# A change to a kernel

A Trainium2 kernel in Tile. Each change is traced through the code before it is run; then its result is given, and at the end why.

## The inputs

From the reference program:

~~~python
D_MODEL = 1024
BATCH = 1
SEQ = 1024
DEPTH = 1
N_META = 16
POOL_WIDTH = D_MODEL // 2
POOL_WINDOWS = (2, 4, 8, 16)
POOL_GROUP = POOL_WIDTH // len(POOL_WINDOWS)
N_HEADS = 8
HEAD_DIM = 64
ATTN_WIDTH = N_HEADS * HEAD_DIM
Q_BLOCK = 128
RMS_EPS = 1e-6
IN_SIZES = (POOL_WIDTH, POOL_WIDTH, ATTN_WIDTH, ATTN_WIDTH, ATTN_WIDTH, ATTN_WIDTH, N_HEADS, D_MODEL, D_MODEL)
N_IN = 2 * POOL_WIDTH + 4 * ATTN_WIDTH + N_HEADS + 2 * D_MODEL
kernel_name = "gated_pool_forgetting_attn_hybrid"
_drawn_inputs = setup_inputs
def setup_inputs(seed: int = 0) -> dict:
    key = jax.random.key(seed)
    ks = jax.random.split(key, 12)
    f0 = sum(IN_SIZES[:6])
    x = jax.random.normal(ks[0], (BATCH, SEQ, D_MODEL), jnp.float32)
    meta_tokens = jax.random.normal(ks[1], (N_META, D_MODEL), jnp.float32)
    norm_g = 1.0 + 0.02 * jax.random.normal(ks[2], (DEPTH, D_MODEL), jnp.float32)
    w_in = jax.random.normal(ks[3], (DEPTH, D_MODEL, N_IN), jnp.float32) * D_MODEL ** -0.5
    w_in = w_in.at[:, :, f0:f0 + N_HEADS].multiply(0.1)
    b_forget = (jnp.linspace(1.0, 6.0, N_HEADS, dtype=jnp.float32)[None, :]
                + 0.1 * jax.random.normal(ks[4], (DEPTH, N_HEADS), jnp.float32))
    pool_w = jax.random.normal(ks[5], (DEPTH, len(POOL_WINDOWS), POOL_GROUP, POOL_GROUP), jnp.float32) * POOL_GROUP ** -0.5
    pool_scale = 1.0 + 0.1 * jax.random.normal(ks[6], (DEPTH, POOL_WIDTH), jnp.float32)
    w_up_pool = jax.random.normal(ks[7], (DEPTH, POOL_WIDTH, D_MODEL), jnp.float32) * POOL_WIDTH ** -0.5
    w_up_attn = jax.random.normal(ks[8], (DEPTH, ATTN_WIDTH, D_MODEL), jnp.float32) * ATTN_WIDTH ** -0.5
    w_out = jax.random.normal(ks[9], (DEPTH, D_MODEL, D_MODEL), jnp.float32) * D_MODEL ** -0.5
    final_norm_g = 1.0 + 0.02 * jax.random.normal(ks[10], (D_MODEL,), jnp.float32)
    return {"x": x, "meta_tokens": meta_tokens, "norm_g": norm_g, "w_in": w_in,
            "b_forget": b_forget, "pool_w": pool_w, "pool_scale": pool_scale,
            "w_up_pool": w_up_pool, "w_up_attn": w_up_attn, "w_out": w_out,
            "final_norm_g": final_norm_g}
def setup_inputs(seed=0):
    import zlib
    import numpy as np
    out = dict(_drawn_inputs(seed))
    spreads = {}
    factors = {'meta_tokens': 5.035, 'norm_g': 6.331, 'final_norm_g': 2.922}
    for name, (base, spread) in spreads.items():
        noise = np.random.default_rng([zlib.crc32(name.encode()), seed]).standard_normal(out[name].shape)
        drawn = base * np.exp(spread * noise) if base else spread * noise
        out[name] = __import__('jax').numpy.asarray(drawn.astype(out[name].dtype))
    for name, factor in factors.items():
        out[name] = (out[name] * factor).astype(out[name].dtype)
    return out
~~~

## The kernel

This version passes the check below. Parts that the changes do not touch are left out, as marked.

~~~python
from contextlib import ExitStack
import concourse.bass as bass
import concourse.tile as tile
from concourse import mybir
from concourse._compat import with_exitstack
from concourse.masks import make_identity
F32 = mybir.dt.float32
F32R = mybir.dt.float32r
AF = mybir.ActivationFunctionType
ALU = mybir.AluOpType
AX = mybir.AxisListType
D = 1024
NM = 16
SEQ = 1024
L = NM + SEQ
KO = D // 128
H = 8
EPS = 1e-6
NEG = -1e30
KB = 128
NB = 9
KS = tuple(min(KB * b, L - KB) for b in range(NB))
OWN = L - KB * (NB - 1)
COL_U, COL_Z, COL_Q, COL_K, COL_V, COL_ZA = 0, 512, 1024, 1536, 2048, 2560
COL_F, COL_GP, COL_GA = 3072, 3080, 4104
PIECES = ((0, 384), (384, 768), (768, 1040))
# ... lines 27 to 34 stand in the diff
TAIL = 900.0
FIRST = 2200.0
NPH = 3
LAG = 2
NRC = 2
EVAC = (((0, 1),), ((0,), (1,)))
WARM = (4, 0)
def r32(ap):
    return ap.bitcast(F32)
def mm_ns(n):
    return max(n * 0.4219, 107.0)
@with_exitstack
def tile_hybrid_block(ctx, tc, x, meta, norm_g, w_in, b_forget, pool_w, pool_scale,
# ... lines 48 to 55 left out
    PS = bass.MemoryType.PSUM
# ... lines 57 to 59 left out
    cst = ctx.enter_context(tc.tile_pool(name="cst", bufs=1))
    HX = ExitStack()
    hp = HX.enter_context(tc.tile_pool(name="hp", bufs=1, side="right"))
    fill_up(cst, "lead")
    wp = ctx.enter_context(tc.tile_pool(name="wp", bufs=2))
    gp = ctx.enter_context(tc.tile_pool(name="gp", bufs=13))
    stg = ctx.enter_context(tc.tile_pool(name="stg", bufs=2))
    sm = ctx.enter_context(tc.tile_pool(name="sm", bufs=2))
    fill_up(sm, "rest")
    A = ExitStack()
    ap_ = A.enter_context(tc.tile_pool(name="ap", bufs=1))
# ... lines 71 to 76 stand in the diff
    ctx.enter_context(tc.manual_schedule(engines={mybir.EngineType.PE}))
    ident = at_.tile([128, 128], F32, name="ident")
    make_identity(nc, ident)
    epsp = cst.tile([128, 1], F32, name="epsp")
    nc.vector.memset(epsp, -0.5)
    mask = at_.tile([KB, KB], F32, name="mask")
    nc.vector.memset(mask, 0.0)
    nc.gpsimd.affine_select(out=mask, in_=mask, pattern=[[1, KB]], compare_op=ALU.is_ge, fill=NEG,
                            base=0, channel_multiplier=-1)
    tail = at_.tile([KB, OWN], F32, name="tail")
    nc.vector.memset(tail, 0.0)
    nc.gpsimd.affine_select(out=tail, in_=tail, pattern=[[1, OWN]], compare_op=ALU.is_ge, fill=NEG,
                            base=KB - OWN, channel_multiplier=-1)
    nc.gpsimd.affine_select(out=tail, in_=tail, pattern=[[0, OWN]], compare_op=ALU.is_ge, fill=NEG,
                            base=OWN - KB, channel_multiplier=1)
    own = at_.tile([KB, 1], F32, name="own")
    nc.vector.memset(own, 1.0)
    nc.gpsimd.affine_select(out=own, in_=own, pattern=[[0, 1]], compare_op=ALU.is_ge, fill=0.0,
                            base=OWN - KB, channel_multiplier=1)
    negc = at_.tile([KB, NB, H], F32, name="negc")
# ... lines 97 to 126 left out
    def split_w(srcs, pool=None, tags=("wh", "wl")):
        raw = wp.tile([128, KO, 128], F32, name="raw")
        k0 = 0
        for s in srcs:
            nc.sync.dma_start(raw[:, k0:k0 + s.shape[1], :], s)
            k0 += s.shape[1]
        hi = (pool or wp).tile([128, KO, 128], F32R, name="whi", tag=tags[0])
        lo = (pool or wp).tile([128, KO, 128], F32R, name="wlo", tag=tags[1])
        for k in range(0, KO, 4):
            nc.scalar.activation(hi[:, k:k + 4], raw[:, k:k + 4], AF.Copy)
        for k in range(0, KO, 2):
            ins = nc.gpsimd.tensor_tensor(lo[:, k:k + 2], raw[:, k:k + 2], r32(hi[:, k:k + 2]), op=ALU.subtract)
        los.append(ins)
        return hi, lo
    def w_chunk(col, **kw):
        return split_w([w_in2[:, :, col:col + 128]], **kw)
    def g_mm3(ps, terms):
        seq = [(lh, rh) for lh, ll, rh, rl in terms] + [(lh, rl) for lh, ll, rh, rl in terms] + \
              [(ll, rh) for lh, ll, rh, rl in terms]
        n = ps.shape[-1]
# ... lines 147 to 155 stand in the diff
        for _ in g:
            pass
    gb = [psG.tile([128, 512], F32, name=f"gb{j}") for j in range(2)]
    junk = gp.tile([128, D], F32, name="junk", tag="g")
    def norm_load(i):
        c0 = i * 128
        n = min(128, L - c0)
        xt = ap_.tile([128, D], F32, name="xt", tag="s", bufs=6)
        nc.sync.dma_start(xt[:n], meta if n < 128 else x2[c0:c0 + n, :])
        return xt
# ... lines 166 to 173 left out
    def norm_t(i0, xt, n, parts=(0, 1)):
        c0 = i0 * 128
        if n < 128:
            both = psT.tile([128, KO, n], F32, name="pt")
# ... lines 178 to 185 left out
        for j in parts:
            if (2 * i0 + j) % 3 == 2:
                pt = psG.tile([128, 4, 128], F32, name="pn")
            else:
                pt = psT.tile([128, 4, 128], F32, name="pt")
            for i in range(4):
                nc.tensor.transpose(pt[:, i, :n], xt[:n, (4 * j + i) * 128:(4 * j + i + 1) * 128], ident[:n, :n])
            h_ = hh4[j][:, :, c0:c0 + n]
            nc.scalar.activation(h_, pt[:, :, :n], AF.Copy)
            last = nc.vector.tensor_tensor(hl4[j][:, :, c0:c0 + n], pt[:, :, :n], r32(h_), op=ALU.subtract)
# ... lines 196 to 202 left out
    def alloc_q(p, zero=True):
        for e in range(2):
            QA[p, e] = gp.tile([128, SEQ], F32R, name="qa", tag="g")
            QL[p, e] = gp.tile([128, SEQ], F32R, name="ql", tag="g")
# ... lines 207 to 211 left out
    def keys_of(t0, t1):
        r = [(0, min(t1, SEQ) - t0, t0 + NM)]
        if t1 > SEQ:
            r.append((SEQ - t0, t1 - t0, 0))
        return [(slice(a, b), slice(d, d + b - a)) for a, b, d in r]
    def q_piece(p, w, c0, c1):
        ps = yield from g_proj(w, c0, c1)
# ... lines 219 to 233 left out
    def k_piece(p, w, t0, t1):
        ps = yield from g_proj(w, t0, t1)
        for group in EVAC[p > 0]:
            for e in group:
                a, o = rows(e)
                for c, d in keys_of(t0, t1):
                    nc.scalar.activation(KA[p, e][a, d], ps[a, c], AF.Copy)
            for e in group:
                a, o = rows(e)
                for c, d in keys_of(t0, t1):
                    nc.vector.tensor_tensor(KA[p, e][o, d], ps[a, c], r32(KA[p, e][a, d]), op=ALU.subtract)
    def v_piece(p, w, t0, t1):
        ps = yield from g_proj(w, t0, t1)
        for c, d in keys_of(t0, t1):
            nc.scalar.activation(VT[p][:, d], ps[:, c], AF.Copy)
    def v_alloc(p):
# ... lines 250 to 256 stand in the diff
                nc.tensor.transpose(pt[:, n], VT[p][:, KS[b]:KS[b] + KB], ident)
                n += 1
                yield 109.0
        for e in range(2):
            n = 0
            for b0, b1 in parts:
                pv = pt[:, n:n + b1 - b0]
                n += b1 - b0
                vh = V[p, e][:, b0:b1, e, :]
                nc.scalar.activation(vh, pv[:, :, e, :], AF.Copy)
                nc.vector.tensor_tensor(V[p, e][:, b0:b1, 1 - e, :], pv[:, :, e, :], r32(vh), op=ALU.subtract)
    def f_q(p):
        w = w_chunk(COL_Q + p * 128)
        alloc_q(p)
        for c0, c1 in HALVES:
            yield from q_piece(p, w, c0, c1)
    def f_k(p):
        w = w_chunk(COL_K + p * 128)
        alloc_k(p)
        for c0, c1 in PIECES:
            yield from k_piece(p, w, c0, c1)
    def f_v(p):
# ... lines 279 to 281 left out
        for c0, c1 in PIECES:
            yield from v_piece(p, w, c0, c1)
            if c0:
                yield from v_blocks(p, {384: (1, 3), 768: (3, 6)}[c0])
    spill, stores, evacs = {}, [], []
    def f_raw(key, col):
        w = w_chunk(col)
        dt = dr.tile([128, SEQ], F32, name=f"sp_{key[0]}{key[1]}")
        spill[key] = dt
        for c0, c1 in HALVES:
            ps = yield from g_proj(w, c0, c1)
            st = stg.tile([128, 512], F32, name="st")
            evacs.append(nc.scalar.activation(st, ps, AF.Copy))
            stores.append(nc.sync.dma_start(dt[:, c0:c1], st))
    def f_u(g):
# ... lines 297 to 299 left out
        for c0, c1 in PIECES:
            ps = yield from g_proj(w, c0, c1)
# ... lines 302 to 305 left out
            stores.append(last)
    class Fill:
        def __init__(self):
            self.must, self.free, self.debt, self.now, self.cur, self.last = [], [], 0.0, 0, None, None
        def add(self, name, g, gate=0, apart=False):
            self.must.append((name, g, gate, apart))
        def add_free(self, g):
            self.free.append(("free", g, 0, False))
        def _step(self):
            if self.cur is None:
                m = self.must[0] if self.must else None
                if m and m[2] <= self.now and not (m[3] and self.last != "free" and self.free):
                    self.cur = self.must.pop(0)
                elif self.free:
                    self.cur = self.free.pop(0)
# ... lines 321 to 327 left out
        def pull(self, ns):
            self.debt += ns
            while self.debt > 0:
# ... lines 331 to 335 left out
        def until(self, *names):
            while any(m[0] in names for m in self.must) or (self.cur is not None and self.cur[0] in names):
                assert self._step() is not None
            self.debt = min(self.debt, 0.0)
        def drain(self):
            while self._step() is not None:
                pass
    F = Fill()
    SM = ExitStack()
    SM.enter_context(tc.manual_schedule())
# ... lines 346 to 359 left out
    def load_raw(col, pool=None, tag="raw", parts=1):
        raw = (pool or wp).tile([128, KO, 128], F32, name="raw", tag=tag)
        for k in range(0, KO, KO // parts):
            nc.sync.dma_start(raw[:, k:k + KO // parts], w_in2[:, k:k + KO // parts, col:col + 128])
        return raw
    def split_hi(raw, pool, tag):
        hi = pool.tile([128, KO, 128], F32R, name="whi", tag=tag)
        nc.scalar.activation(hi, raw, AF.Copy)
        return hi
    def split_lo(raw, hi, pool, tag):
        lo = pool.tile([128, KO, 128], F32R, name="wlo", tag=tag)
        nc.gpsimd.tensor_tensor(lo, raw, r32(hi), op=ALU.subtract)
# ... lines 372 to 384 left out
    wq = [wp.tile([128, KO, 128], F32R, name=n, tag=t) for n, t in (("whi", "wh"), ("wlo", "wl"))]
# ... lines 386 to 392 left out
    hk_ = split_hi(rk, wp, "wh")
    wk = split_lo(rk, hk_, wp, "wl")
# ... lines 395 to 398 left out
    for t0, t1 in ((0, 256), (256, 512), (512, 768), (768, L)):
        todo += [("q", t0, min(t1, SEQ)), ("k", t0, t1), ("v", t0, t1)]
    for n, (kind, t0, t1) in enumerate(todo):
        if n + 4 < 8:
            xts[n + 4] = norm_load(n + 4)
        if kind == "q":
            run(q_piece(0, wq, t0, t1))
        elif kind == "k":
            run(k_piece(0, wk, t0, t1))
        else:
            g = v_piece(0, wv, t0, t1)
# ... lines 410 to 421 left out
        if n == 2:
            zero_q(0)
        if n == 4:
            wf = at_.tile([128, KO, H], F32, name="wf", bufs=1)
            nc.sync.dma_start(wf, w_in2[:, :, COL_F:COL_F + H])
        if n == 8:
            wfs = at_.tile([128, KO, 2 * H], F32R, name="wfs", bufs=1)
            nc.vector.tensor_copy(wfs[:, :, :H], wf)
            nc.vector.tensor_tensor(wfs[:, :, H:], wf, r32(wfs[:, :, :H]), op=ALU.subtract)
# ... lines 431 to 436 stand in the diff
    nc.sync.dma_start(psc, pool_scale[0].rearrange("(g c) -> c g", c=128))
    SM.close()
    def gates():
        fT = gp.tile([16, L], F32, name="fT", tag="g")
        tri = gp.tile([KB, 2, KB], F32, name="tri", tag="g")
        nc.gpsimd.memset(tri, 1.0)
        nc.gpsimd.affine_select(out=tri[:, 0, :], in_=tri[:, 0, :], pattern=[[1, KB]], compare_op=ALU.is_ge,
                                fill=0.0, base=0, channel_multiplier=-1)
        for t0, t1 in PIECES:
            ps = pj.tile([128, 512], F32, name="pj")
            for i in range(2 * KO):
                nc.tensor.matmul(ps[:16, :t1 - t0], wfs[:, i % KO, :], (hh if i < KO else hl)[i % KO][:, t0:t1],
                                 start=(i == 0), stop=(i == 2 * KO - 1))
            for c, d in keys_of(t0, t1):
                nc.vector.tensor_copy(fT[:, d], ps[:16, c])
        F.pull(LATENCY)
        pt = psT.tile([128, 512], F32, name="pt")
        for b in range(NB):
            nc.tensor.transpose(pt[:, b * 16:(b + 1) * 16], fT[:, KS[b]:KS[b] + KB], ident[:16, :16])
        fz = sm.tile([KB, 384], F32, name="fz", bufs=1)
        z, lf, u, d, one = [fz[:, n * NB * H:(n + 1) * NB * H].rearrange("p (b h) -> p b h", h=H) for n in range(5)]
        car = at_.tile([KB, NB, H], F32, name="car", bufs=1)
        pv = pt[:, :NB * 16].rearrange("p (b j h) -> p b j h", j=2, h=H)
        bb = bfb[:, None, :].to_broadcast([KB, NB, H])
# ... lines 461 to 477 left out
        F.pull(8 * LATENCY)
        pc = psT.tile([128, 512], F32, name="pt")
        lff = lf.rearrange("p b h -> p (b h)")
        nc.tensor.matmul(pc[:KB, :NB * H], tri[:, 0, :], lff, start=True, stop=True)
        nc.tensor.matmul(pc[:KB, 128:128 + NB * H], tri[:, 1, :], lff, start=True, stop=True)
        nc.vector.memset(car[:, 0, :], 0.0)
        for b in range(1, NB):
            nc.vector.tensor_tensor(car[:, b, :], car[:, b - 1, :], pc[:KB, 128 + (b - 1) * H:128 + b * H], op=ALU.add)
        nc.vector.tensor_tensor(negc, car, pc[:KB, :NB * H].rearrange("p (b h) -> p b h", h=H), op=ALU.add)
        F.pull(LATENCY)
    pw = wp.tile([128, KO, 128], F32, name="raw")[:, :4]
# ... lines 489 to 495 left out
    for p in range(4):
        for n in ("y", "y2"):
            spill[n, p] = dr.tile([128, SEQ], F32, name=f"sp_{n}{p}")
# ... lines 499 to 503 left out
    for j in range(4, 8):
        spill["ga", j] = dr.tile([128, SEQ], F32, name=f"sp_ga{j}")
# ... lines 506 to 510 left out
    def rows_of(t):
        return t.rearrange("(k p) c -> p k c", p=128)
# ... lines 513 to 517 left out
    def add(dst, src):
        d, r = [t.rearrange("r c -> (r c)").rearrange("(p m) -> p m", m=2048) for t in (dst, src)]
        behind(nc.gpsimd.dma_start(d, r, accum_op=ALU.add, max_dma_last_dim=8192), trs[-1])
    trs = []
    def put_h(n):
        put(rows_of(HS[n]), hblock(hh4, n))
        put(rows_of(HS["l" + n]), hblock(hl4, n))
# ... lines 525 to 561 left out
    def gsrc(n, q):
        if n in (2, 3, 5, 6):
            return GSRC[n][:, {"a": 0, "b": 256, "g": 512}[q]:][:, :256]
        return GSRC[n][1] if q == "g" else GSRC[n][0][:, 256 * (q == "b"):][:, :256]
    HSRC = [None, None, HS["B"], HS["A"], HS["C"], HS["X"], HS["22"]]
    class Unit:
        def __init__(self, p, e, half):
            self.p, self.e, self.half = p, e, half
            self.q0 = 512 * half
            self.t0 = NM + self.q0
            self.nb = 5 if half == 0 else NB
            self.kb = [KB] * self.nb
            self.c0 = [max(0, b * KB - self.t0) for b in range(self.nb)]
            self.S, self.P = [], {}
# ... lines 576 to 586 stand in the diff
            ka, qa, ql = KA[p, e], QA[p, e], QL[p, e]
            d1 = max(0, min(512, b * KB + KB - t0))
            own_keys = b == NB - 1
            if b == 0:
                self.m = psT.tile([KB, 512], F32, name="pt")
            m = self.m
            if b % 2 == 0:
# ... lines 594 to 600 stand in the diff
            nb_ = negc[:kb, b, h:h + 1]
            f0 = max(d1, c0)
            if d1 > c0:
                j = t0 + c0 - b * KB
                mk = tail if own_keys else mask[:, j:j + d1 - c0]
                nc.vector.scalar_tensor_tensor(s[:kb, c0:d1], ps[:kb, c0:d1], nb_, mk, op0=ALU.add, op1=ALU.add)
            if f0 < 512:
                nc.scalar.activation(s[:kb, f0:], ps[:kb, f0:], AF.Identity, bias=nb_)
            S0 = self.S[0]
            if b == 0:
                nc.scalar.activation(m, S0, AF.Copy)
            else:
                nc.vector.tensor_tensor(m[:kb, c0:], m[:kb, c0:], s[:kb, c0:], op=ALU.max)
        def maxes(self, extra=0.0, hook=None):
            F.pull(LM1 + extra)
            mt = ap_.tile([KB, 512], F32, name="mt")
# ... lines 617 to 628 left out
            self.pm = psT.tile([128, 512], F32, name="pt")
            nc.vector.transpose(self.pm, mx[:, :, None].to_broadcast([128, 16, 32]))
            F.pull(LM2)
        def soft(self, b):
            kb, c0 = self.kb[b], self.c0[b]
            s = self.S[b]
            if b == 0:
                self.po = psO.tile([128, 512], F32, name="po")
                self.acc = ap_.tile([KB, 512], F32, name="acc", bufs=2)
            nc.vector.tensor_tensor(s[:kb, c0:], s[:kb, c0:], self.pm[:kb, c0:], op=ALU.subtract)
            exps.append(nc.scalar.activation(s[:kb, c0:], s[:kb, c0:], AF.Exp))
            ph = ap_.tile([128, 512], F32R, name="ph", bufs=NPH)
            pl = ap_.tile([128, 512], F32R, name="pl", bufs=NPH)
            nc.scalar.activation(ph[:kb, c0:], s[:kb, c0:], AF.Copy)
            dves.append(nc.vector.tensor_tensor(pl[:kb, c0:], s[:kb, c0:], r32(ph[:kb, c0:]), op=ALU.subtract))
            self.P[b] = (ph, pl)
            acc, S0 = self.acc, self.S[0]
            if b == 1:
                if c0:
                    nc.gpsimd.tensor_copy(acc[:, :c0], S0[:, :c0])
                accs.append(nc.gpsimd.tensor_tensor(acc[:, c0:], S0[:, c0:], s[:, c0:], op=ALU.add))
            elif b > 1:
                accs.append(nc.gpsimd.tensor_tensor(acc[:kb, c0:], acc[:kb, c0:], s[:kb, c0:], op=ALU.add))
            if b >= LAG:
                self.av(b - LAG)
        def av(self, b):
            kb, c0 = self.kb[b], self.c0[b]
            v = V[self.p, self.e][:kb, b].rearrange("p j d -> p (j d)")
            for i, r in enumerate(self.P.pop(b)):
# ... lines 658 to 671 left out
    def merged(a, c):
        out_ = []
        for lst in (a, c):
            tot = sum(s[0] for s in lst) or 1
            acc = 0.0
            for s in lst:
                out_.append(((acc + 0.5 * s[0]) / tot, s))
                acc += s[0]
        for _, (w, dve, pe, f) in sorted(out_, key=lambda t: t[0]):
            f()
            F.pull(max(0.0, PACE * dve - pe))
    cols = {"gp": COL_GP, "ga": COL_GA, "za": COL_ZA, "zp": COL_Z}
    raws = [(n, j) for n, c in (("gp", 8), ("ga", 4)) for j in range(c)]
    for g in (3, 2, 1, 0):
        F.add_free(f_u(g))
    for key in raws:
        F.add_free(f_raw(key, cols[key[0]] + 128 * key[1]))
# ... lines 689 to 695 stand in the diff
    gates()
    run(v_blocks(0, (6, 9), (0, 1)))
    def sums_at(i, tr):
        trs.append(tr)
        sums_of(i)
        if i % 4 == 1 and i > 1:
            add_y(i // 4 - 1)
    units = [Unit(p, e, half) for p in range(4) for e in range(2) for half in range(2)]
    merged(list(units[0].a_steps()), [])
    units[0].maxes(FIRST)
    for i, u in enumerate(units):
        nxt = units[i + 1] if i + 1 < 16 else None
        F.now = i
        if nxt is not None and nxt.p != u.p:
            F.until(f"q{nxt.p}", f"k{nxt.p}")
        merged(list(nxt.a_steps()) if nxt else [], list(u.c_steps()))
        for b in range(u.nb - LAG, u.nb):
            F.pull(TAIL)
            u.av(b)
        if i == 1:
            after(nc.scalar.activation(pwh, pw, AF.Copy), exps[-1])
            nc.gpsimd.tensor_tensor(pwl, pw, r32(pwh), op=ALU.subtract)
# ... lines 718 to 724 stand in the diff
        if i == 14:
            g_w0 = [[gp.tile([128, 2, 512], F32R, name="gw0", tag="g") for _ in range(2)] for _ in range(2)]
            for k in range(2):
                after(nc.scalar.activation(g_w0[0][k], g_raw0[k], AF.Copy), exps[-1])
                for c in range(0, 2):
                    for h0 in (0, 256):
                        after(nc.gpsimd.tensor_tensor(g_w0[1][k][:, c, h0:h0 + 256], g_raw0[k][:, c, h0:h0 + 256],
                                                      r32(g_w0[0][k][:, c, h0:h0 + 256]), op=ALU.subtract), accs[-1])
        if nxt is not None and nxt.p != u.p:
            F.until(f"v{nxt.p}")
            pair_fill(nxt.p + 1)
    F.drain()
    last_dve = dves[-1]
    A.close()
    P_.close()
    bp = ctx.enter_context(tc.tile_pool(name="bp", bufs=1, reuse_waits="tile"))
    p8 = ctx.enter_context(tc.tile_pool(name="p8", bufs=3, space=PS, reuse_waits="tile"))
    def btile(name, dt=F32, tag="b"):
# ... lines 743 to 749 stand in the diff
        yh = hq.tile([128, SEQ], F32R, name="yh", tag="w")
        yl = hq.tile([128, SEQ], F32R, name="yl", tag="w")
        plh, pll = chains[g][1:]
        for c0, c1 in HALVES:
            ps = p8.tile([128, 512], F32, name="pj")
            run(g_mm3(ps, [(pwh[:, g], pwl[:, g], plh[:, c0:c1], pll[:, c0:c1])]))
            nc.vector.scalar_tensor_tensor(zp[g][:, c0:c1], ps, psc[:, g:g + 1], zp[g][:, c0:c1],
                                           op0=ALU.mult, op1=ALU.mult)
            nc.scalar.activation(yh[:, c0:c1], zp[g][:, c0:c1], AF.Copy)
            if g > 1:
                pool_tt(yl[:, c0:c1], zp[g][:, c0:c1], r32(yh[:, c0:c1]), ALU.subtract)
            else:
                nc.vector.tensor_tensor(yl[:, c0:c1], zp[g][:, c0:c1], r32(yh[:, c0:c1]), op=ALU.subtract)
        ypl[g] = (yh, yl)
    def attn_in(p):
        y = gp.tile([128, SEQ], F32, name="y", tag="g")
        nc.sync.dma_start(y, spill["y", p])
        Y[p] = y
    RC = {}
    def rc_in(p):
        RC[p] = rc = gp.tile([128, SEQ], F32, name="rc", tag="g")
        for e in range(2):
            rw = recs.rearrange("(h c) r -> h (c r)", h=H)[4 * e + p:4 * e + p + 1]
            nc.sync.dma_start(rc[rows(e)[0]], rw.to_broadcast([64, SEQ]))
    def attn_norm(p):
        nc.vector.tensor_tensor(Y[p], Y[p], RC[p], op=ALU.mult)
    def attn_out(p):
        nc.vector.tensor_tensor(Y[p], Y[p], za[p], op=ALU.mult)
        yh = hq.tile([128, SEQ], F32R, name="yah", tag="h")
        yl = hq.tile([128, SEQ], F32R, name="yal", tag="h")
        nc.scalar.activation(yh, Y[p], AF.Copy)
        nc.vector.tensor_tensor(yl, Y[p], r32(yh), op=ALU.subtract)
        ya.append((yh, yl))
    def pool_chain(g):
# ... lines 784 to 789 left out
        while step < win:
# ... lines 791 to 797 left out
            yield
        nc.vector.scalar_tensor_tensor(u[:, NM:], s[:, NM:], 1.0 / win, u[:, NM:], op0=ALU.mult, op1=ALU.subtract)
        chains[g] = [u]
        yield
    def pool_split(g):
        u = chains[g][0]
        plh, pll = [gp.tile([128, SEQ], F32R, name=n, tag="g") for n in ("plh", "pll")]
        nc.scalar.activation(plh, u[:, NM:], AF.Copy)
        nc.vector.tensor_tensor(pll, u[:, NM:], r32(plh), op=ALU.subtract)
        chains[g] += [plh, pll]
# ... lines 808 to 811 left out
    def acc_in(k):
        nc.sync.dma_start(zp[k % 2].rearrange("p (u c) -> p u c", u=2), accd[:, 2 * k:2 * k + 2])
    def acc_sum(k):
        at = zp[2 + k % 2]
        sall = XE[1][:, 0, :256].rearrange("p (u j) -> p u j", j=16)
        nc.vector.transpose(at, zp[k % 2])
        nc.vector.tensor_reduce(sall[:, 2 * k:2 * k + 2].rearrange("p u j -> p (u j)"),
                                at.rearrange("p (j b) -> p j b", b=32), axis=AX.X, op=ALU.add)
        if k + 2 < 8:
            acc_in(k + 2)
        if k == 7:
            nc.sync.dma_start(sums.rearrange("u p j -> p u j"), sall)
    def sums_in():
        for p in range(4):
            nc.sync.dma_start(lall[32 * p:32 * p + 32],
                              sums[4 * p:4 * p + 4].rearrange("u (a r) j -> r u a j", r=32))
    def sums_out():
        nc.vector.tensor_reduce(rall.rearrange("p (u j) -> p u j", u=4), lall.rearrange("p u a j -> p u j a"),
                                axis=AX.X, op=ALU.add)
        nc.vector.reciprocal(rall, rall)
        nc.vector.transpose(fin[:, 320:], rall)
        nc.sync.dma_start(recs.rearrange("(b p) r -> p b r", p=128), rect)
    chains, ya, zp, za = {}, [], {}, {}
# ... lines 835 to 843 stand in the diff
            nc.sync.dma_start(raw_h[n][k], rows_of(HSRC[n])[:, 2 * k:2 * k + 2])
    def w_split(e):
        n, i = e
        raw = raw_w[n, "aabbgg"[i]][:, :, 128 * (i % 2):][:, :, :128]
        op = bp.tile([128, 2, 4, 128], F32R, name="gw", tag="y", bufs=6)
        op_w[e] = op
        nc.scalar.activation(op[:, 0], raw, AF.Copy)
        if splits[0] % 3 == 2:
            nc.vector.tensor_tensor(op[:, 1], raw, r32(op[:, 0]), op=ALU.subtract)
        else:
            for k in (0, 2):
                nc.gpsimd.tensor_tensor(op[:, 1, k:k + 2], raw[:, k:k + 2], r32(op[:, 0, k:k + 2]), op=ALU.subtract)
        splits[0] += 1
    splits = [0]
    def h_split(n):
        op_h[n] = [[hq.tile([128, 2, 512], F32R, name="gh", tag="h") for _ in range(2)] for _ in range(2)]
        hi, lo = op_h[n]
        for k in range(2):
            nc.scalar.activation(hi[k], raw_h[n][k], AF.Copy, scale=-1.0 if n == 2 else 1.0)
        for k in range(2):
            if n == 2:
                nc.vector.scalar_tensor_tensor(lo[k], raw_h[n][k], -1.0, r32(hi[k]), op0=ALU.mult, op1=ALU.subtract)
            else:
                nc.vector.tensor_tensor(lo[k], raw_h[n][k], r32(hi[k]), op=ALU.subtract)
    def stat(n, i, p, k):
# ... lines 869 to 875 stand in the diff
    onto, banks = {}, [0]
    def g_prod(e):
        n, i = e
        if i < 4 and n in (0, 2, 5, 6):
            ps = ga_[i]
        else:
            ps = gb_[banks[0] % 4]
            banks[0] += 1
        onto[e] = ps
        m, fresh = 0, i > 3 or n not in (2, 5, 6)
        for p, q in ((0, 0), (0, 1), (1, 0)):
            for k in range(4):
                nc.tensor.matmul(ps, stat(n, i, p, k), op_h[n][q][k // 2][:, k % 2],
                                 start=fresh and m == 0, stop=m == 11, skip_group_check=True)
                m += 1
    def keep(dst, ps):
        evacs.append(nc.scalar.activation(dst, ps, AF.Copy))
    def silu(z, ps, scale=1.0):
# ... lines 894 to 900 stand in the diff
        while later:
            nc.sync.dma_start(*later.pop(0))
    def stage():
        return stg.tile([128, 512], F32, name="st")
    def evict(e):
        n, i = e
        ps = onto[e]
        if i < 4:
            if n == 0:
                keep(za[i][:, T0_], ps)
            elif n == 1:
                plus_(za[i][:, T0_], ps)
            elif n == 2:
                keep(zp[i][:, T0_], ps)
            elif n == 3:
                keep(zp[i][:, T1_], ps)
# ... lines 917 to 926 stand in the diff
        x, r = [t[:, i - 4] for t in XE]
        if n == 0:
            keep(x, ps)
        elif n in (1, 6):
            st = stage()
            plus_(st, ps, x)
            g_store(i, T0_ if n == 1 else T1_, st)
        elif n == 2:
            plus_(x, ps)
        elif n == 3:
            keep(r, ps)
        elif n == 4:
# ... lines 939 to 941 left out
            g_store(i + 2, T0_, st)
        else:
            plus_(x, ps)
            pool_tt(r, r, x, ALU.add)
            g_store(i + 2, T1_, r)
    for i in range(4):
        za[i], zp[i] = btile("za"), btile("zp")
    XE = [bp.tile([128, 2, 512], F32, name=n, tag="xe", bufs=2) for n in ("gx", "ge")]
    U = {}
    def u_in(g):
# ... lines 952 to 962 stand in the diff
    M2 = ExitStack()
    M2.enter_context(tc.manual_schedule())
    halves = {}
    def split_next(e):
# ... lines 967 to 981 stand in the diff
    c2_, c1_ = pool_chain(2), pool_chain(1)
    hq = None
    before = {
# ... lines 985 to 1018 stand in the diff
        split_next(e)
    for x, e in enumerate(order[:38]):
        if x == 0:
            g_prod(order[0])
            g_prod(order[1])
        if 4 <= x + AH < 42:
            split_next(order[x + AH])
        if x + 2 < 38:
# ... lines 1027 to 1032 stand in the diff
            g_flush()
        for f in extra.get(e, ()):
            f()
    G, gt, muls = {}, {}, []
    def up_weights(j, a):
        raw = wp.tile([128, 4, 128], F32, name="rawu", tag="raw")
        nc.sync.dma_start(raw, (wup_p, wup_a)[a][:, :, j * 128:(j + 1) * 128])
        wh = wp.tile([128, 4, 128], F32R, name="whu", tag="wh")
        wl = wp.tile([128, 4, 128], F32R, name="wlu", tag="wl")
        last = nc.scalar.activation(wh, raw, AF.Copy)
        nc.vector.tensor_tensor(wl, raw, r32(wh), op=ALU.subtract)
# ... lines 1044 to 1048 left out
    def up(j, a, ws, sg_, prev=None):
# ... lines 1050 to 1054 left out
            after(ins, prev)
        if a:
            G[j] = gp.tile([128, SEQ], F32, name="G", tag="g")
        for c0, c1 in HALVES:
            ps = bank()
            run(g_mm3(ps, [(wh[:, k, :], wl[:, k, :], y[k][0][:, c0:c1], y[k][1][:, c0:c1])
                           for k in ((0, 1, 2, 3) if a else (3, 2, 1, 0))]))
            muls.append(nc.vector.tensor_tensor(sg_[:, c0:c1], ps, sg_[:, c0:c1], op=ALU.mult))
            if a:
                nc.vector.tensor_tensor(G[j][:, c0:c1], sg_[:, c0:c1], gt[j][:, c0:c1], op=ALU.add)
# ... lines 1065 to 1070 stand in the diff
        g_prod((6, i))
        evict((6, i + 1) if n else (6, 5))
        if n < 2:
            rows_[n, 0] = gate_row(n, 0)
    g_flush()
    evict((6, 0))
    ws[1, 0] = up_weights(1, 0)
    M2.close()
    W = {}
    T_ = (slice(0, 512), slice(512, 1024))
    WSRC = [WB["11"], WB["21"], TD[2], TD[1], TD[3], WB["22"], TD[4]]
    def w_load(n, h):
        tag, bufs = ("xe", 2) if (2 * n + h) % 8 > 5 else ("y", 6)
# ... lines 1084 to 1087 left out
    def operand(tag):
        return [[hq.tile([128, 2, 512], F32R, name="op" + tag, tag=tag) for _ in range(2)] for _ in range(2)]
# ... lines 1090 to 1114 left out
    for n, s in enumerate(steps):
# ... lines 1116 to 1119 left out
        up(*s, ws.pop(s), rows_.pop(s), nxt)
# ... lines 1121 to 1133 left out
                    split_op(opA, k, side(G, k, "11"))
                    split_op(opB, k, wk(0, k))
            if j == 5:
                s_second(0)
            if 4 < j < 7:
                s_second(j - 4)
    fgb = gp.tile([128, D], F32, name="fgb", tag="g")
    nc.scalar.dma_start(fgb, bass.AP(tensor=final_g.tensor, offset=final_g.offset, ap=[[0, 128], [1, D]]))
    xr = {}
    for r in (0, 4, 1, 5, 2, 6, 3, 7):
# ... lines 1144 to 1150 stand in the diff
        n = 0
        for p, q in ((0, 0), (0, 1), (1, 0)):
            for k in range(4):
                nc.tensor.matmul(ps, pick(A_, k, p)[:, i * 128:(i + 1) * 128], pick(B_, k, q)[:, c0:c1],
                                 start=start and n == 0, stop=n == 11, skip_group_check=True)
                n += 1
    def plus(r, c0, ps):
        part = xr[r][:, c0:c0 + ps.shape[-1]]
        if c0 < 512:
            return part, nc.vector.tensor_tensor(part, ps, part, op=ALU.add)
        return part, nc.vector.tensor_tensor(part, part, ps, op=ALU.subtract)
    def gain(r, c0, c1, eng):
        tt(xr[r][:, c0:c1], xr[r][:, c0:c1], fgb[:, c0:c1], ALU.mult, eng)
    def arrive(r, c0, ps):
        part, add = plus(r, c0, ps)
# ... lines 1166 to 1172 left out
        marks.append((add, nc.scalar.activation(sq[:, :ps.shape[-1]], part, AF.Square, scale=D ** -0.5,
# ... lines 1174 to 1179 left out
    def store(r, c):
        o, t = wp.tile([128, D], F32, name="o", tag=("wh", "wl")[r % 2]), tots[r]
# ... lines 1182 to 1209 left out
        ps = ba if n in (0, 2, 4, 6) else bb_
# ... lines 1211 to 1241 left out
def kernel(**inputs):
# ... lines 1243 to 1249 left out
    for name in _INS:
        a = _np.ascontiguousarray(inputs[name])
        arrays[f"in_{name}_dram"] = a
        args.append(nc.dram_tensor(f"in_{name}_dram", a.shape, _mybir.dt.from_np(a.dtype), kind="ExternalInput").ap())
    for i, (shape, dtype) in enumerate(_OUTS):
        dt = _mybir.dt.from_np(_np.dtype(dtype))
        args.append(nc.dram_tensor(f"out_{i}_dram", shape, dt, kind="ExternalOutput").ap())
# ... lines 1257 to 1261 left out
~~~

## The check

Each version is built for the chip and then run in the instruction-level simulator with its race detector on. The run must end, and the outputs must be finite and agree with the reference within bounds. A version can fail by a data race, a semaphore race, a deadlock, NaN or inf, wrong values, a read of memory that it has not written, or a refusal by the build. The simulator fills memory that was never written with NaN and refuses most reads of bytes that still belong to an earlier tile. Tile gives a tile its slot at its first write; tiles of one tag take their slots in the order in which the code first writes them, while other ready work may be reordered; a deadlock over slots is found when the kernel is built.

## Change 1, to the kernel above

~~~diff
--- before.py
+++ after.py
@@ -27,8 +27,8 @@
 HROW = 1088
 PADS = {"lead": 32, "rest": 0}
 HALVES = ((0, 512), (512, 1024))
-PJ, PT = 3, 2
-PACE = 1.0
+PJ, PT = 2, 2
+PACE = 0.95
 LATENCY = 1800.0
 LAT2 = 1600.0
 LM1, LM2 = 1400.0, 1800.0
@@ -71,6 +71,7 @@
     at_ = A.enter_context(tc.tile_pool(name="at", bufs=1))
     dr = ctx.enter_context(tc.tile_pool(name="dr", bufs=1, space=bass.MemoryType.DRAM))
     pj = ctx.enter_context(tc.tile_pool(name="pj", bufs=PJ, space=PS))
+    pk = ctx.enter_context(tc.tile_pool(name="pk", bufs=1, space=PS))
     psT = ctx.enter_context(tc.tile_pool(name="psT", bufs=PT, space=PS))
     G_, P_ = ExitStack(), ExitStack()
     psG = G_.enter_context(tc.tile_pool(name="psG", bufs=1, space=PS))
@@ -147,9 +148,17 @@
         for i, (a, b) in enumerate(seq):
             nc.tensor.matmul(ps, a, b, start=(i == 0), stop=(i == len(seq) - 1))
             yield mm_ns(n)
+    turn, spare = [0], [True]
+    def third(pool, name):
+        turn[0] += 1
+        if turn[0] % 3 == 0:
+            return pk.tile([128, 512], F32, name="pj")
+        return pool.tile([128, 512], F32, name=name)
+    def fill_bank():
+        return third(pj, "pj") if spare[0] else pj.tile([128, 512], F32, name="pj")
     def g_proj(w, t0, t1):
         wh, wl = w
-        ps = pj.tile([128, 512], F32, name="pj")[:, :t1 - t0]
+        ps = fill_bank()[:, :t1 - t0]
         yield from g_mm3(ps, [(wh[:, k, :], wl[:, k, :], hh[k][:, t0:t1], hl[k][:, t0:t1]) for k in range(KO)])
         return ps
     def run(g):
@@ -250,7 +259,7 @@
         for e in range(2):
             V[p, e] = ap_.tile([KB, NB, 2, 64], F32R, name="V", bufs=3)
     def v_blocks(p, *parts):
-        pt = pj.tile([128, 4, 2, 64], F32, name="pj")
+        pt = fill_bank().rearrange("p (n e d) -> p n e d", e=2, d=64)
         n = 0
         for b0, b1 in parts:
             for b in range(b0, b1):
@@ -431,6 +440,7 @@
         if n in (4, 7, 10):
             run(v_blocks(0, (max(1, 2 * (n // 3) - 2), 2 * (n // 3))))
     G_.close()
+    spare[0] = False
     psS = P_.enter_context(tc.tile_pool(name="psS", bufs=2, space=PS, reuse_waits="tile"))
     psO = P_.enter_context(tc.tile_pool(name="psO", bufs=1, space=PS, reuse_waits="tile"))
     nc.sync.dma_start(bfb, bass.AP(tensor=b_forget.tensor, offset=b_forget.offset, ap=[[0, 128], [1, H]]))
@@ -576,11 +586,11 @@
         def a_steps(self):
             for b in range(self.nb):
                 w = 512 - self.c0[b]
-                yield w, 1.05 * w + 165 + 300 * (b * KB + KB > self.t0), 2 * mm_ns(w), (lambda b=b: self.qk(b))
+                yield w, 0.8 * w + 110 + 250 * (b * KB + KB > self.t0), 2 * mm_ns(w), (lambda b=b: self.qk(b))
         def c_steps(self):
             for b in range(self.nb):
                 w = 512 - self.c0[b]
-                yield w, 2.6 * w + 376, 2 * mm_ns(w), (lambda b=b: self.soft(b))
+                yield w, 2.8 * w + 390, 2 * mm_ns(w), (lambda b=b: self.soft(b))
         def qk(self, b):
             p, e, q0, t0, kb, c0 = self.p, self.e, self.q0, self.t0, self.kb[b], self.c0[b]
             h = 2 * p + e
@@ -594,7 +604,7 @@
                 self.st = ap_.tile([KB, 2, 512], F32, name="S", tag="s", bufs=6)
             s = self.st[:, b % 2, :]
             self.S.append(s)
-            ps = psS.tile([128, 512], F32, name="ps")
+            ps = third(psS, "ps")
             k0 = KS[b]
             nc.tensor.matmul(ps[:kb, c0:], ka[:, k0:k0 + kb], qa[:, q0 + c0:q0 + 512], start=True, stop=False)
             nc.tensor.matmul(ps[:kb, c0:], ka[:, k0:k0 + kb], ql[:, q0 + c0:q0 + 512], start=False, stop=True)
@@ -689,7 +699,7 @@
     def pair_fill(p):
         if p < 4:
             F.add(f"q{p}", f_q(p))
-            F.add(f"k{p}", f_k(p))
+            F.add(f"k{p}", f_k(p), apart=True)
             F.add(f"v{p}", f_v(p), 4 * p - 2)
             F.add(f"v{p}", v_blocks(p, (6, 9), (0, 1)), 4 * p - 2, apart=True)
     pair_fill(1)
@@ -718,7 +728,7 @@
         if nxt is not None:
             nxt.maxes(hook=lambda tr: sums_at(i, tr))
         u.finish()
-        if i == 13:
+        if i == 12:
             g_raw0 = [gp.tile([128, 2, 512], F32, name="graw", tag="g") for _ in range(2)]
             for k in range(2):
                 put(g_raw0[k], rows_of(GSRC[0][0])[:, 2 * k:2 * k + 2])
@@ -743,7 +753,7 @@
         return bp.tile([128, SEQ], dt, name=name, tag=tag, bufs=8)
     def bank():
         cnt[0] += 1
-        return (pj if cnt[0] % 2 else p8).tile([128, 512], F32, name="pj")
+        return ((pj, p8, pj, p8, pk, p8)[cnt[0] % 6]).tile([128, 512], F32, name="pj")
     cnt = [0]
     ypl = {}
     def pool_mm(g):
@@ -835,9 +845,13 @@
     raw_h, op_h, op_w, raw_w = {}, {}, {}, {}
     for n in range(2):
         op_h[n] = [[d[n][:, 2 * k:2 * k + 2, :512] for k in range(2)] for d in (hh4, hl4)]
-    def pair_in(n, q):
-        raw_w[n, q] = wp.tile([128, 4, 256], F32, name="graw", tag="raw")
-        nc.sync.dma_start(raw_w[n, q], rows_of(gsrc(n, q)))
+    room, homes = ["raw", "raw"], {}
+    def pairs_in():
+        while pairs and room:
+            e = pairs.pop(0)
+            homes[e] = tag = room.pop(0)
+            raw_w[e] = (wp if tag == "raw" else hq).tile([128, 4, 256], F32, name="graw", tag=tag)
+            nc.sync.dma_start(raw_w[e], rows_of(gsrc(*e)))
     def h_in(n):
         raw_h[n] = [wp.tile([128, 2, 512], F32, name="hraw", tag=t) for t in ("wh", "wl")]
         for k in range(2):
@@ -869,7 +883,7 @@
         if n == 0 and i < 4:
             return g_w0[p][k // 2][:, k % 2, i * 128:(i + 1) * 128]
         return op_w[n, i][:, p, k]
-    ga_ = [pool.tile([128, 512], F32, name=n) for pool, n in ((pj, "pj"), (pj, "pj"), (pj, "pj"), (psT, "pt"))]
+    ga_ = [pool.tile([128, 512], F32, name=n) for pool, n in ((pj, "pj"), (pj, "pj"), (pk, "pj"), (psT, "pt"))]
     gb_ = [pool.tile([128, 512], F32, name=n) for pool, n in ((p8, "pj"), (p8, "pj"), (p8, "pj"), (psT, "pt"))]
     T0_, T1_ = slice(0, 512), slice(512, 1024)
     order = [(n, i) for n in range(7) for i in {5: (3, 2, 1, 0, 4, 5), 6: (4, 5, 3, 2, 1, 0)}.get(n, range(6))]
@@ -894,7 +908,14 @@
         evacs.append(nc.scalar.activation(z, ps, AF.Silu, scale=scale))
     def plus_(dst, ps, a=None):
         return nc.vector.tensor_tensor(dst, ps, dst if a is None else a, op=ALU.add)
-    later = []
+    later, due, clock = [], [], [0]
+    def defer(k, f):
+        due.append((clock[0] + k, f))
+    def run_due(x):
+        clock[0] = x
+        for d in [d for d in due if d[0] <= x]:
+            due.remove(d)
+            d[1]()
     def g_store(j, half, src):
         later.append((spill["ga", j][:, half], src))
     def g_flush():
@@ -917,10 +938,10 @@
             elif n == 4:
                 plus_(zp[i][:, T0_], ps)
                 pool_tt(zp[i][:, T0_], zp[i][:, T0_], zp[i][:, T1_], ALU.add)
-                silu(zp[i][:, T0_], zp[i][:, T0_], -1.0)
+                defer(3, lambda: silu(zp[i][:, T0_], zp[i][:, T0_], -1.0))
             elif n == 5:
                 plus_(zp[i][:, T1_], ps)
-                silu(zp[i][:, T1_], zp[i][:, T1_], -1.0)
+                defer(1, lambda: silu(zp[i][:, T1_], zp[i][:, T1_], -1.0))
             else:
                 silu(za[i][:, T1_], ps)
             return
@@ -952,11 +973,10 @@
         U[g] = gp.tile([128, L], F32, name="u", tag="g")
         nc.sync.dma_start(U[g], spill["u", g])
     pairs = [(0, "g")] + [(n, q) for n in range(1, 7) for q in {5: "bag", 6: "gba"}.get(n, "abg")]
-    pair_in(*pairs.pop(0))
+    pairs_in()
     u_in(3)
     acc_in(0)
     acc_in(1)
-    pair_in(*pairs.pop(0))
     h_in(2)
     u_in(2)
     run(pool_chain(3))
@@ -967,15 +987,17 @@
         w_split(e)
         q = e[0], "aabbgg"[e[1]]
         halves[q] = halves.get(q, 0) + 1
-        if halves[q] == 2 and pairs:
-            pair_in(*pairs.pop(0))
+        if halves[q] == 2:
+            room.append(homes[q])
+            pairs_in()
     c0_ = pool_chain(0)
     def open_hq():
         nonlocal hq
         HX.close()
         hq = ctx.enter_context(tc.tile_pool(name="hq", bufs=8, side="right", reuse_waits="tile"))
     def pad_hq():
-        hq.tile([128, SEQ], F32, name="wpad", tag="w")
+        room.extend(("w", "w"))
+        pairs_in()
         hq.tile([128, SEQ], F32, name="pad", bufs=1)
     def steps_of(g):
         return lambda: next(g, None)
@@ -985,34 +1007,37 @@
         (1, 3): [open_hq, lambda: h_split(2), lambda: h_in(4), lambda: pad_hq()],
     }
     extra = {
-        (0, 0): [lambda: acc_sum(0), lambda: u_in(1)],
-        (0, 1): [lambda: acc_sum(1), lambda: h_in(3)],
-        (0, 2): [lambda: acc_sum(2), lambda: u_in(0)],
-        (0, 3): [lambda: acc_sum(3)],
+        (0, 0): [steps_of(c2_), lambda: u_in(1)],
+        (0, 1): [steps_of(c2_), lambda: acc_sum(0), lambda: h_in(3)],
+        (0, 2): [lambda: acc_sum(1), lambda: u_in(0)],
+        (0, 3): [lambda: acc_sum(2)],
+        (0, 4): [lambda: acc_sum(3)],
         (0, 5): [lambda: acc_sum(4)],
         (1, 1): [lambda: acc_sum(5), lambda: attn_in(0)],
-        (1, 4): [lambda: acc_sum(6), lambda: attn_in(1)],
-        (1, 5): [lambda: acc_sum(7), sums_in],
-        (2, 0): [lambda: h_split(3), lambda: h_in(5), lambda: attn_in(2)],
-        (2, 1): [steps_of(c2_), lambda: attn_in(3)],
-        (2, 2): [steps_of(c2_), sums_out],
-        (2, 3): [steps_of(c2_)],
-        (2, 4): [steps_of(c2_)],
-        (2, 5): [steps_of(c1_), lambda: rc_in(0), lambda: rc_in(1)],
-        (3, 0): [steps_of(c1_)],
+        (1, 4): [lambda: acc_sum(6)],
+        (1, 5): [lambda: acc_sum(7), lambda: attn_in(1)],
+        (2, 0): [lambda: h_split(3), lambda: h_in(5), sums_in],
+        (2, 1): [steps_of(c2_), lambda: attn_in(2)],
+        (2, 2): [steps_of(c2_), steps_of(c1_)],
+        (2, 3): [steps_of(c1_), sums_out],
+        (2, 4): [steps_of(c1_), lambda: attn_in(3)],
+        (2, 5): [lambda: rc_in(0), lambda: rc_in(1)],
+        (3, 0): [steps_of(c0_)],
         (3, 1): [lambda: h_split(4), lambda: h_in(6)],
-        (3, 2): [steps_of(c1_), steps_of(c0_)],
-        (3, 3): [steps_of(c0_), lambda: pool_split(3)],
+        (3, 2): [steps_of(c0_)],
+        (3, 3): [lambda: pool_split(3)],
         (3, 4): [lambda: attn_norm(0)],
         (3, 5): [lambda: pool_split(2)],
         (4, 1): [lambda: h_split(5)],
+        (4, 2): [lambda: rc_in(2)],
         (4, 3): [lambda: pool_split(1)],
-        (4, 4): [lambda: rc_in(2)],
-        (5, 3): [lambda: h_split(6), lambda: attn_norm(1), lambda: rc_in(3)],
+        (4, 5): [lambda: attn_norm(1), lambda: rc_in(3)],
+        (5, 3): [lambda: h_split(6)],
         (5, 2): [lambda: attn_norm(2)],
-        (5, 1): [lambda: attn_norm(3), lambda: silu(za[0][:, T0_], za[0][:, T0_])],
-        (5, 0): [lambda: pool_split(0), lambda: silu(za[1][:, T0_], za[1][:, T0_])],
-        (5, 4): [lambda: silu(za[2][:, T0_], za[2][:, T0_]), lambda: silu(za[3][:, T0_], za[3][:, T0_])],
+        (5, 1): [lambda: attn_norm(3)],
+        (5, 0): [lambda: pool_split(0), lambda: silu(za[0][:, T0_], za[0][:, T0_])],
+        (5, 4): [lambda: silu(za[1][:, T0_], za[1][:, T0_]), lambda: silu(za[2][:, T0_], za[2][:, T0_])],
+        (6, 4): [lambda: silu(za[3][:, T0_], za[3][:, T0_])],
     }
     AH = 4
     for e in order[4:AH]:
@@ -1027,6 +1052,7 @@
             g_prod(order[x + 2])
         for f in before.get(e, ()):
             f()
+        run_due(x)
         if x:
             evict(order[x - 1])
         if x % 3 == 2:
@@ -1065,6 +1091,7 @@
         if not a:
             gt[j] = sg_
     ws, rows_ = {}, {}
+    run_due(99)
     ws[0, 0] = up_weights(0, 0)
     for n, i in enumerate((3, 2, 1, 0)):
         pool_mm(i)
@@ -1144,7 +1171,7 @@
         xr[r] = btile("xr")
         nc.sync.dma_start(xr[r], x2[r * 128:(r + 1) * 128, :])
     bk = [pool.tile([128, 512], F32, name=n) for pool, n in
-          ((pj, "pj"), (pj, "pj"), (pj, "pj"), (psT, "pt"), (p8, "pj"), (p8, "pj"), (p8, "pj"), (psT, "pt"))]
+          ((pj, "pj"), (pj, "pj"), (pk, "pj"), (psT, "pt"), (p8, "pj"), (p8, "pj"), (p8, "pj"), (psT, "pt"))]
     ba, bb_ = bk[:4], bk[4:]
     sss, tots, cnts, marks = {}, {}, {}, []
     def prod(ps, A_, B_, i, start, c0=0, c1=512):
~~~

### Trace

1. The diff, in order:
   - `PJ` goes 3 to 2 and `PACE` changes. A new PSUM pool `pk` has one bank.
   - `third` and `fill_bank` send every third tile to `pk`. `g_proj`, `v_blocks` and `qk` use them, and `spare[0] = False` follows `G_.close()`.
   - Step costs change. `k{p}` gets `apart=True`. The `g_raw0` load moves from i 13 to 12.
   - `bank()`, `ga_` and `bk` take one tile from `pk`.
   - `pair_in` becomes `pairs_in` with `room` and `homes`, using tags "raw" (wp) and "w" (hq).
   - `defer` and `run_due` delay two kinds of `silu`.
   - The `extra` table is reordered: chain steps, `acc_sum`, `attn_in`, `sums_in`, `sums_out`, `rc_in`, `attn_norm`, `silu`. Pool `gp` tag "g" (13 slots) is touched.

2. PSUM count. First phase: pj 2, pk 1, psT 2, and psG with `gb0`, `gb1`, `pn` at one bank each is 3. Total 8 of 8. Later psS 2 and psO 1 replace psG, again 8. In the product phase p8 has 3 and the total is 8. `ga_` takes pj, pj, pk, psT and `gb_` takes p8 three times and psT, which matches the slots.

3. Does the rotating `pk` bank block itself? With turn 3, 6, 9 the next `pk` tile needs the previous one's evacuation, traced earlier on ScalarE or VectorE. In `qk` the readers of `ps` are the `scalar_tensor_tensor` and the `activation` in the same step. In the fill phase `spare[0]` is False, so a fill cannot hold `pk` while its generator is suspended. In the first phase `g_proj` is driven by `run` to its evacuation. No self-wait appears.

4. `v_blocks` view: 512 columns rearranged as (n e d) with e=2, d=64 gives n=4. `pt[:, n]` is [128,2,64], as in the old [128,4,2,64].

5. `bank()`: index `cnt % 6` gives p8, pj, p8, pk, p8, pj for counts 1 to 6. Each bank is drained by an instruction traced before reuse. Nothing is left open here.

6. `defer` closures: `i` is a local of each `evict` call and is not reassigned, so the lambda sees its own value. Evict (4,0) runs at x=25 and is due at 28. `run_due(99)` would flush any rest before `pool_mm`, which reads `zp`. The n=4 deferral touches T0_ only and n=5 touches T1_ only, so the silu arrives once on each half.

7. `pairs_in`: `room` starts with two "raw" entries, so (0,"g") and the next pair load. On the second half of a pair, `room.append(homes[q])` and the next load follow the two splits. `pad_hq` runs after `open_hq` and adds two "w" tiles, 4 KiB each, the same size as `yh`. `raw_w[n, q]` has the same key as `raw_w[e]`. These loads hold their place in tag order.

8. Chain steps. Windows 8, 4, 2 take 3, 2, 1 doubling steps plus one final yield: 4, 3, 2 calls, as the old table gave. New: c2 at (0,0), (0,1), (2,1), (2,2); c1 at (2,2), (2,3), (2,4); c0 at (3,0), (3,2). `u_in(1)` and `u_in(0)` precede theirs. Each chain finishes before its `pool_split`. The scratch inside `pool_chain` is in left-out lines.

9. The statistics order: `acc_sum(7)` (1,5), `sums_in` (2,0), `sums_out` (2,3), `rc_in` (2,5). Program order is kept, and `zp` is first kept into by evict (2,0), traced after `acc_sum(7)`.

10. Now the 13 slots of `gp` tag "g". Do the moved `rc_in(2)` and `attn_norm(1)` still fit? Holders start as 4 `gw0`, U3, U2; then U1 at (0,0) and U0 at (0,2) make 8. The `gw0` tiles die after (0,3), leaving 4. `attn_in` at (1,1), (1,5), (2,1), (2,4) makes 8. `rc_in(0)`, `rc_in(1)` at (2,5) make 10.
    - (3,3) `pool_split(3)`: plus 2 is 12, U3 released, 11.
    - (3,4) `attn_norm(0)`: rc0 released, 10.
    - (3,5) `pool_split(2)`: 12, U2 released, 11.
    - (4,2) `rc_in(2)`: 12.
    - (4,3) `pool_split(1)`: `plh` makes 13, `pll` would be the 14th.

11. Check against the old table. Before (4,3) there were 11; `pool_split(1)` reached 13 and fell to 12; (4,4) `rc_in(2)` made 13; (5,3) `attn_norm(1)` freed one, then `rc_in(3)` made 13. The old order peaks at exactly 13, so the count agrees with the passing code.

12. Who could free a slot for `pll` at (4,3)? Live are U1, U0, Y0 to Y3, plh and pll of groups 3 and 2, rc1, rc2, and the new `plh`. U1 is read by the `pll` instruction itself: `nc.vector.tensor_tensor(pll, u[:, NM:], r32(plh), ...)`. The Y tiles live to `attn_out`, the split tiles to `pool_mm`, U0 to (5,0). rc1 is freed by `attn_norm(1)`, now at (4,5), a VectorE instruction traced after `pll`. rc2 is freed at (5,2).

13. Could `attn_norm(1)` overtake? The phase sits in `M2.enter_context(tc.manual_schedule())`, with no engine subset, unlike the earlier `engines={mybir.EngineType.PE}`. VectorE therefore keeps code order, and the Trainium skill's PSUM page calls its queue strict FIFO. `pll` waits for a slot whose only early release is behind it on its own engine.

14. Weighing: banks, closures, chain counts and pair loads close. The slot cycle at (4,3) rests on printed tile calls and on code order, and holds on every schedule of that block. The unseen `pool_chain` scratch could only add holders, unless it drops U early. The forecast is that the build finds a deadlock over the "g" slots.

Verdict before the run: it deadlocks (chance of passing: 12 in 100).

### Result

The version deadlocked.

~~~text
DeadlockException: Deadlock detected!
Tile pll_5893 (needed by I-5895, InstTensorTensor from kernel.py::816) is waiting for a slot of tag 'g' of pool 'gp' (bufs=13); all of that tag's slots are held by plh_5760, plh_5800, plh_5892, pll_5761, pll_5801, rc_5671, rc_5868, u_5275, u_5323, y_5427, y_5527, y_5583, y_5648.
Tile graw_5919 (needed by I-5920, InstDMACopy from kernel.py::854) is waiting for a slot of tag 'raw' of pool 'wp' (bufs=2); all of that tag's slots are held by graw_5745, graw_5875.
If the tiles on a line above must be live at the same time, raise bufs= for their tag or give some of them another tag.
  line 1284, in kernel: with _tile.TileContext(nc) as tc:
~~~

## Trying a fix

Steps 10 to 13 found it: `pll_5893` is group 1's, `rc_5671` is rc1, and `rc_5868` is the early `rc_in(2)` that took slot 13. The "raw" line follows: `graw_5919` needs a VectorE split behind `pll`. The load must come after `pool_split(1)` frees `u`.

~~~diff
--- before.py
+++ after.py
@@ -1030,6 +1030,6 @@
         (3, 5): [lambda: pool_split(2)],
         (4, 1): [lambda: h_split(5)],
-        (4, 2): [lambda: rc_in(2)],
         (4, 3): [lambda: pool_split(1)],
+        (4, 4): [lambda: rc_in(2)],
         (4, 5): [lambda: attn_norm(1), lambda: rc_in(3)],
         (5, 3): [lambda: h_split(6)],
~~~

Eleven "g" tiles stand before (4,3); `pool_split(1)` reaches 13 and U1 leaves 12. `rc_in(2)` makes 13, `attn_norm(1)` frees one for `rc_in(3)`, and the norms of 2 and 3 leave 11 for `pool_split(0)`. The peak is 13 of 13. The patch adds no tile. The remaining risk is a fault that the deadlock hid, in the deferred `silu` calls, the "w" loads or the later `pk` banks. Chance of passing: 85 in 100.

The patched version passed the check.

The pass confirms that `rc_in(2)` at `(4, 4)` fits and that nothing else fails; the patched version was not run on a chip. It cures the fault for the check and gives up only that load's earlier place. Two slips: "took slot 13" is false, since `rc_in(2)` made the count 12 and `plh` took the thirteenth; "must come after" is too strong, since `attn_norm(1)` before `rc_in(2)` leaves room too.

## Why change 1 failed

The rule that decides the case is that tiles held at once under one tag cannot exceed `bufs`, and the message states it. A release counts only if it can run before the blocked write, and here it stood later on the same engine. Before the change, `pool_split(1)` came ahead of `rc_in(2)`, so the split released a `u` before the next `rc` tile took a slot. No spare slot protected these lines, only that order.

On a chip. The build stops while the instructions are being ordered, so no program exists and nothing reaches a chip.

The trace in hindsight. The forecast was right, and steps 10 to 13 decided it. The thirteen holders leave no place for scratch of `pool_chain`, which settles the doubt in step 14. Step 13 assumed that `manual_schedule` without `engines` keeps VectorE in code order; the result agrees, though no printed line defines it. Step 7 did not run the "raw" tag through to the second wait in the message, which disappeared together with the first in the patched version.

To carry over. When a hand-ordered table of steps is rearranged, tally the live tiles of each shared tag entry by entry. Where the tally passes `bufs`, check whether a releasing access can run before the blocked write. It cannot if it stands behind that write in the fixed order of one engine, as here, or if it depends on that write in another way.
